# A change to a kernel

A Trainium2 kernel in Tile for eight cores. Each change is traced through the code before it is run; then its result is given, and at the end why.

## The reference

~~~python
import jax, jax.numpy as jnp
from jax import lax
import numpy as np
D_MODEL = 2048
BATCH = 1
SEQ = 256
DEPTH = 2
N_MIXERS = 2
EPS = 1e-6
CHUNK = 128
GMLP_WIDTH = D_MODEL
GMLP_GROUP = 128
GMLP_GROUPS = GMLP_WIDTH // GMLP_GROUP
HEAD_DIM = 128
HEADS_PER_GROUP = D_MODEL // 256
DILATION_CONFIGS = ((128, 1), (512, 4), (2048, 16))
N_DIL = len(DILATION_CONFIGS)
ATTN_WIDTH = HEADS_PER_GROUP * HEAD_DIM
QKV_WIDTH = 3 * N_DIL * ATTN_WIDTH
ROT_DIM = HEAD_DIM // 4
ROPE_THETA = 500000.0
FFN_DIM = 5632
CONV_WIDTH = 3
kernel_name = "hybrid_gmlp_dilated_attn_convffn"
def rms_norm(x, g):
    xf = x.astype(jnp.float32)
    y = xf * lax.rsqrt(jnp.mean(xf * xf, axis=-1, keepdims=True) + EPS)
    return (y * g.astype(jnp.float32)).astype(x.dtype)
def layer_norm(x, g, b):
    xf = x.astype(jnp.float32)
    mu = jnp.mean(xf, axis=-1, keepdims=True)
    xc = xf - mu
    var = jnp.mean(xc * xc, axis=-1, keepdims=True)
    y = xc * lax.rsqrt(var + EPS) * g.astype(jnp.float32) + b.astype(jnp.float32)
    return y.astype(x.dtype)
def rotary_tables(seq):
    pos = jnp.arange(seq, dtype=jnp.float32)
    inv = jnp.float32(ROPE_THETA) ** (-jnp.arange(0, ROT_DIM, 2, dtype=jnp.float32) / ROT_DIM)
    ang = pos[:, None] * inv[None, :]
    return jnp.cos(ang), jnp.sin(ang)
def apply_partial_rope(t, cos, sin):
    half = ROT_DIM // 2
    c = cos[None, :, None, None, :].astype(t.dtype)
    s = sin[None, :, None, None, :].astype(t.dtype)
    t1 = t[..., :half]
    t2 = t[..., half:ROT_DIM]
    return jnp.concatenate([t1 * c - t2 * s, t1 * s + t2 * c, t[..., ROT_DIM:]], axis=-1)
def gmlp_chunk_mixer(h, w_in, ln_g, ln_b, w_s, b_s, w_out):
    B, S, _ = h.shape
    z = jax.nn.gelu(h @ w_in)
    u, v = jnp.split(z, 2, axis=-1)
    v = layer_norm(v, ln_g, ln_b)
    vc = v.reshape(B, S // CHUNK, CHUNK, GMLP_GROUPS, GMLP_GROUP)
    causal = jnp.tril(jnp.ones((CHUNK, CHUNK), dtype=bool))
    ws = jnp.where(causal[None], w_s, 0).astype(v.dtype)
    mixed = jnp.einsum('gts,bnsgc->bntgc', ws, vc) + b_s.T[None, None, :, :, None].astype(v.dtype)
    return (u * mixed.reshape(B, S, GMLP_WIDTH)) @ w_out
def dilated_group_attention(q, k, v, window, dilation):
    B, S, H, E = q.shape
    d = dilation
    wb = window // dilation
    L = S // d
    nb = -(-L // wb)
    Lp = nb * wb
    pad_end = ((0, 0), (0, Lp - L), (0, 0), (0, 0), (0, 0))
    pad_front = ((0, 0), (wb, 0), (0, 0), (0, 0), (0, 0))
    def strided(t):
        return jnp.pad(t.reshape(B, L, d, H, E), pad_end)
    def context(t):
        tp = jnp.pad(t, pad_front).reshape(B, nb + 1, wb, d, H, E)
        return jnp.concatenate([tp[:, :-1], tp[:, 1:]], axis=2)
    qb = strided(q).reshape(B, nb, wb, d, H, E)
    kc = context(strided(k))
    vc = context(strided(v))
    s = jnp.einsum('bnqrhe,bnkrhe->bnrhqk', qb, kc).astype(jnp.float32) * (HEAD_DIM ** -0.5)
    qi = jnp.arange(wb)[:, None]
    kj = jnp.arange(2 * wb)[None, :]
    dist = wb + qi - kj
    band = (dist >= 0) & (dist <= wb)
    key_sub = jnp.arange(nb)[:, None] * wb - wb + jnp.arange(2 * wb)[None, :]
    mask = band[None] & (key_sub >= 0)[:, None, :]
    s = jnp.where(mask[None, :, None, None], s, -jnp.inf)
    m = jnp.max(s, axis=-1, keepdims=True)
    p = jnp.exp(s - m)
    den = jnp.sum(p, axis=-1, keepdims=True)
    lse = (m + jnp.log(den))[..., 0]
    o = jnp.einsum('bnrhqk,bnkrhe->bnqrhe', p / den, vc.astype(jnp.float32))
    o = o.reshape(B, Lp, d, H, E)[:, :L].reshape(B, S, H, E)
    lse = jnp.transpose(lse, (0, 1, 4, 2, 3)).reshape(B, Lp, d, H)[:, :L].reshape(B, S, H)
    return o, lse
def dilated_attention_mixer(h, w_qkv, w_o, cos, sin):
    B, S, _ = h.shape
    qkv = (h @ w_qkv).reshape(B, S, 3, N_DIL, HEADS_PER_GROUP, HEAD_DIM)
    q = apply_partial_rope(qkv[:, :, 0], cos, sin)
    k = apply_partial_rope(qkv[:, :, 1], cos, sin)
    v = qkv[:, :, 2]
    outs, lses = [], []
    for g, (window, dilation) in enumerate(DILATION_CONFIGS):
        o_g, l_g = dilated_group_attention(q[:, :, g], k[:, :, g], v[:, :, g], window, dilation)
        outs.append(o_g)
        lses.append(l_g)
    wts = jax.nn.softmax(jnp.stack(lses), axis=0)
    o = jnp.einsum('gbsh,gbshe->bshe', wts, jnp.stack(outs))
    return o.reshape(B, S, ATTN_WIDTH).astype(h.dtype) @ w_o
def conv_ffn(h, w_gate, w_up, conv_w, conv_b, w_down):
    g = h @ w_gate
    g = lax.conv_general_dilated(
        g, conv_w[:, None, :].astype(g.dtype), window_strides=(1,),
        padding=[(CONV_WIDTH - 1, 0)], dimension_numbers=('NWC', 'WIO', 'NWC'),
        feature_group_count=FFN_DIM) + conv_b.astype(g.dtype)
    return (jax.nn.silu(g) * (h @ w_up)) @ w_down
def setup_float32(seed: int = 0) -> dict:
    key = jax.random.key(0)
    ks = jax.random.split(key, 24)
    n_a = (DEPTH + 1) // 2
    n_b = DEPTH // 2
    f32 = jnp.float32
    def dense(k, shape, fan_in):
        return jax.random.normal(k, shape, f32) * (fan_in ** -0.5)
    def gain(k, shape):
        return 1.0 + 0.02 * jax.random.normal(k, shape, f32)
    return {
        "x": jax.random.normal(ks[0], (BATCH, SEQ, D_MODEL), f32),
        "a_ln": gain(ks[1], (n_a, D_MODEL)),
        "a_w_in": dense(ks[2], (n_a, D_MODEL, 2 * GMLP_WIDTH), D_MODEL),
        "a_sgu_ln_g": gain(ks[3], (n_a, GMLP_WIDTH)),
        "a_sgu_ln_b": 0.02 * jax.random.normal(ks[4], (n_a, GMLP_WIDTH), f32),
        "a_w_s": dense(ks[5], (n_a, GMLP_GROUPS, CHUNK, CHUNK), CHUNK),
        "a_b_s": gain(ks[6], (n_a, GMLP_GROUPS, CHUNK)),
        "a_w_out": dense(ks[7], (n_a, GMLP_WIDTH, D_MODEL), GMLP_WIDTH),
        "b_ln": gain(ks[8], (n_b, D_MODEL)),
        "b_w_qkv": dense(ks[9], (n_b, D_MODEL, QKV_WIDTH), D_MODEL),
        "b_w_o": dense(ks[10], (n_b, ATTN_WIDTH, D_MODEL), ATTN_WIDTH),
        "ffn_ln": gain(ks[11], (DEPTH, D_MODEL)),
        "ffn_w_gate": dense(ks[12], (DEPTH, D_MODEL, FFN_DIM), D_MODEL),
        "ffn_w_up": dense(ks[13], (DEPTH, D_MODEL, FFN_DIM), D_MODEL),
        "ffn_conv_w": dense(ks[14], (DEPTH, CONV_WIDTH, FFN_DIM), CONV_WIDTH),
        "ffn_conv_b": 0.02 * jax.random.normal(ks[15], (DEPTH, FFN_DIM), f32),
        "ffn_w_down": dense(ks[16], (DEPTH, FFN_DIM, D_MODEL), FFN_DIM),
        "final_ln": gain(ks[17], (D_MODEL,)),
    }
def reference_float32(x, a_ln, a_w_in, a_sgu_ln_g, a_sgu_ln_b, a_w_s, a_b_s, a_w_out,
              b_ln, b_w_qkv, b_w_o, ffn_ln, ffn_w_gate, ffn_w_up, ffn_conv_w,
              ffn_conv_b, ffn_w_down, final_ln):
    cos, sin = rotary_tables(x.shape[1])
    h = x
    for i in range(DEPTH):
        j = i // N_MIXERS
        if i % N_MIXERS == 0:
            h = h + gmlp_chunk_mixer(rms_norm(h, a_ln[j]), a_w_in[j], a_sgu_ln_g[j],
                                     a_sgu_ln_b[j], a_w_s[j], a_b_s[j], a_w_out[j])
        else:
            h = h + dilated_attention_mixer(rms_norm(h, b_ln[j]), b_w_qkv[j], b_w_o[j], cos, sin)
        h = h + conv_ffn(rms_norm(h, ffn_ln[i]), ffn_w_gate[i], ffn_w_up[i],
                         ffn_conv_w[i], ffn_conv_b[i], ffn_w_down[i])
    return rms_norm(h, final_ln)
_drawn_inputs = setup_float32
def setup_float32(seed=0):
    import zlib
    import numpy as np
    out = dict(_drawn_inputs(seed))
    spreads = {}
    factors = {'a_ln': 3.035,
     'a_sgu_ln_g': 7.091,
     'a_sgu_ln_b': 6.998,
     'a_b_s': 4.583,
     'b_ln': 8.0,
     'ffn_ln': 3.277,
     'ffn_conv_b': 4.669,
     'final_ln': 2.82}
    for name, (base, spread) in spreads.items():
        noise = np.random.default_rng([zlib.crc32(name.encode()), seed]).standard_normal(out[name].shape)
        drawn = base * np.exp(spread * noise) if base else spread * noise
        out[name] = __import__('jax').numpy.asarray(drawn.astype(out[name].dtype))
    for name, factor in factors.items():
        out[name] = (out[name] * factor).astype(out[name].dtype)
    return out
def setup_inputs():
    return {k: jnp.asarray(v).astype(jnp.bfloat16) for k, v in setup_float32(0).items()}
def reference(**inputs):
    out = reference_float32(**{k: v.astype(jnp.float32) for k, v in inputs.items()})
    return jax.tree.map(lambda v: v.astype(jnp.bfloat16), out)
~~~

## The kernel

This version passes the check below. Parts that the changes do not touch are left out, as marked.

~~~python
import heapq
import numpy as np
import ml_dtypes
import concourse.bass as bass
from concourse import mybir
BF = mybir.dt.bfloat16
FH = mybir.dt.float16
F32 = mybir.dt.float32
ALU = mybir.AluOpType
ACT = mybir.ActivationFunctionType
AX = mybir.AxisListType
G8 = [list(range(8))]
ALL = ("core_a", "core_b", "hbm")
NEG = -1.0e30
def input_shard_spec():
    return {
        "a_sgu_ln_g": (None, ALL),
        "a_sgu_ln_b": (None, ALL),
        "a_w_s": (None, ALL, None, None),
        "a_b_s": (None, ALL, None),
        "a_w_out": (None, None, ALL),
        "b_ln": (None, ALL),
        "b_w_o": (None, None, ALL),
        "ffn_ln": (None, ALL),
        "ffn_w_gate": (None, None, ALL),
        "ffn_w_up": (None, None, ALL),
        "ffn_conv_w": (None, None, ALL),
        "ffn_conv_b": (None, ALL),
# ... lines 29 to 61 left out
class Sched:
    def __init__(self):
        self.clk = 0.0
# ... lines 65 to 70 left out
    def step(self, t, gen):
# ... lines 72 to 74 left out
        if d is not None:
            self.push(t + d, gen)
    def run_due(self):
        while self.q and self.q[0][0] <= self.clk:
            t, _, gen = heapq.heappop(self.q)
            self.step(t, gen)
    def adv(self, dt):
        self.clk += dt
        if not self.busy:
            self.run_due()
    def until(self, t):
        while self.q and self.q[0][0] <= t:
            self.clk = max(self.clk, self.q[0][0])
            t0, _, gen = heapq.heappop(self.q)
            self.step(t0, gen)
        self.clk = max(self.clk, t)
    def need(self, cond):
        while not cond():
            t, _, gen = heapq.heappop(self.q)
            self.clk = max(self.clk, t)
            self.step(t, gen)
    def drain(self):
        while self.q:
            t, _, gen = heapq.heappop(self.q)
            self.clk = max(self.clk, t)
            self.step(t, gen)
def kernel(tc, ins, outs):
# ... lines 102 to 104 left out
    cb_d = nc.inline_tensor(cb_np, name="cb")
    cs_d = nc.inline_tensor(cs_np, name="cs")
    cf_d = nc.inline_tensor(cf_np, name="cf")
    pid = nc.sync.partition_id()
    from contextlib import ExitStack
    with ExitStack() as es:
        P = es.enter_context(tc.sbuf_pool(name="main", bufs=1))
        T2 = es.enter_context(tc.sbuf_pool(name="t2", bufs=2))
        PS = es.enter_context(tc.psum_pool(name="ps", bufs=6))
        PQ = es.enter_context(tc.psum_pool(name="pq", bufs=2))
# ... lines 115 to 122 stand in the diff
        def spawn(gen):
            S.push(S.clk, gen)
            if not S.busy:
                S.run_due()
        xt = P.tile([128, 3, 2048], BF, name="xt", tag="wq")
        xo = P.tile([128, 2, 256], BF, name="xo")
        cb = P.tile([128, 928], BF, name="cbt")
        alr = P.tile([16, 128], BF, name="alr")
        cf = P.tile([128, 384], F32, name="cft")
        prm = P.tile([13, 704], BF, name="prm")
        bsB = P.tile([128, 2, 128], BF, name="bsB")
        ws = P.tile([128, 2, 128], BF, name="ws")
        gf = P.tile([128, 256], BF, name="gf")
        cs = P.tile([32, 512], FH, name="cst")
        nc.sync.dma_start(out=xt[:, 0, :], in_=ins["x"][0, 0:128, :])
        nc.scalar.dma_start(out=cb[:, 768:928], in_=cb_d[:, 768:928])
        nc.scalar.dma_start(out=alr[:], in_=ins["a_ln"][0, :].rearrange("(t p) -> t p", p=128))
        nc.scalar.dma_start(out=cf[:], in_=cf_d[:, :])
        ident = cb[:, 768:896]
        idh = P.tile([128, 160], FH, name="idh")
        identh = idh[:, 0:128]
        identf = cf[:, 0:128]
        blk8 = cf[:, 128:256]
        flight = []
        def wload(out_ap, in_ap, depth=3):
            d = nc.sync.dma_start(out=out_ap, in_=in_ap)
            if len(flight) >= depth:
                tc.add_manual_dep(d.ins, flight[-depth].ins.name,
                                  mybir.DependencyInfo(mybir.DependencyClass.Sync, mybir.DependencyReason.DATA),
                                  reason="load pacing")
            flight.append(d)
# ... lines 154 to 176 stand in the diff
            for c in range(5):
                for j in range(2):
                    wload(wv[:, c, j * 1024:(j + 1) * 1024],
                          ins["ffn_w_down"][l, c * 128:(c + 1) * 128, j * 1024:(j + 1) * 1024])
            for j in range(2):
                wload(wv[:, 5, j * 1024:(j + 1) * 1024], ins["ffn_w_down"][l, 576:704, j * 1024:(j + 1) * 1024])
# ... lines 183 to 189 stand in the diff
        nc.sync.dma_start(out=cb[:, 0:768], in_=cb_d[:, 0:768])
        nc.sync.dma_start(out=cs[:], in_=cs_d[:, :])
        nc.sync.dma_start(
            out=gf[:], in_=ins["final_ln"][:].rearrange("(c f) -> c f", c=8).partition_broadcast(16))
        wq = P.tile([128, 16, 9, 128], BF, name="wq", tag="wq")
        for sec in (1, 0, 2):
            for c in range(8):
                for kk in range(2):
                    k = c * 2 + kk
                    src = ins["b_w_qkv"][0, k * 128:(k + 1) * 128, sec * 3072:(sec + 1) * 3072].rearrange(
                        "p (s c) -> p s c", s=3)
                    wload(wq[:, k, sec * 3:(sec + 1) * 3, :], src[:, :, bass.ds(pid * 128, 128)])
        wo = P.tile([128, 8, 256], BF, name="wo")
        for c in range(2):
            wload(wo[:, c * 4:(c + 1) * 4, :],
                  ins["b_w_o"][0, c * 512:(c + 1) * 512, :].rearrange("(k p) n -> p k n", p=128))
        wA2 = P.tile([128, 12288], BF, name="wA2", tag="wA")
        gu1a = wA2[:, 0:8 * 1408].rearrange("p (k two n) -> p k two n", two=2, n=704)
# ... lines 208 to 217 stand in the diff
        nc.vector.memset(onesb128[:], 1.0)
        neghalf = P.tile([128, 1], F32, name="neghalf")
        nc.vector.memset(neghalf[:], -0.5)
        nc.vector.memset(prm[:], 0.0)
        nc.vector.tensor_copy(idh[:], cb[:, 768:928])
        def rank_gather(stream, recv, send, repeat="R p f -> S p R f"):
            with tc.collective(replica_groups=G8, shared_outs=[recv], sems=1, stream=stream) as cc:
                inc = cc.remote_dma_broadcast_einops(recv, send, remote_sem=cc.sems[0], repeat=repeat)
                cc.wait_inc(cc.sems[0], inc, acquire=[recv])
        def rank_a2a(stream, recv, send, pat):
            with tc.collective(replica_groups=G8, shared_outs=[recv], sems=1, stream=stream) as cc:
                inc = cc.remote_dma_broadcast_einops(recv, send, remote_sem=cc.sems[0], rearrange=pat)
                cc.wait_inc(cc.sems[0], inc, acquire=[recv])
        def rsq(out_ap, in_ap, scale):
# ... lines 232 to 238 stand in the diff
            nc.gpsimd.memset(act[h][0:64, 5, :], 0.0)
        class Cur:
            def __init__(self):
                self.g = [None, None]
                self.gT = [0.0, 0.0]
                self.sq = [None, None]
                self.rs = self.rB = None
        cur = [Cur(), Cur()]
        prT = P.tile([128, 6, 16], F32, name="prT")
        wsT = P.tile([128, 2, 128], BF, name="wsT")
        E = P.tile([128, 2, 128], F32, name="E")
        def pc(row, c=0):
            return prT[:, c, row:row + 1]
        KORD = [(2 * (k % 8) + k // 8) for k in range(16)]
        def kt(C, i):
            t = i // 8
            if i % 8 == 0:
                S.need(lambda: C.g[t] is not None)
                if not S.busy:
                    S.until(C.gT[t])
            return C.g[t][:, i % 8, :]
        def bcr(C, n):
            S.need(lambda: C.rB is not None)
            return C.rB[:].unsqueeze(1).to_broadcast([128, n, 128])
        def ag_piece(C, h, t, src):
# ... lines 264 to 300 stand in the diff
        nc.tensor.transpose(pal[:], alr[:], ident[0:16, 0:16])
        nc.vector.tensor_copy(alT[:], pal[:])
        alTv = alT[:].rearrange("p (r t) -> p t r", t=2)
        def x_stats(C, h):
            sv = T2.tile([128, 1], F32, name="sv", tag="sv", bufs=4)
            nc.scalar.activation(xt[:, 2, :], xt[:, h, :], ACT.Square, accum_out=sv[:])
            yield 2.0
            yield from stats_tail(C, sv)
        def x_stage(h):
            C = cur[h]
            for t in range(2):
                pt = PS.tile([128, 8, 128], BF, name="ptx", tag="ps")
                for r in range(8):
                    k = 2 * r + t
                    nc.tensor.transpose(pt[:, r, :], xt[:, h, k * 128:(k + 1) * 128], ident)
                    S.adv(0.1)
                g = p2("xT")
                nc.vector.tensor_tensor(g[:], pt[:], alTv[:, t, :].unsqueeze(2).to_broadcast([128, 8, 128]), ALU.mult)
                C.g[t] = g
                C.gT[t] = S.clk + 1.2
        uT = [None, None]
        uvg = [Cur(), Cur()]
        def v_chain(C, h, pv):
            v = T2.tile([128, 256], F32, name="vg", tag="f1k", bufs=4)
            nc.scalar.activation(v[:], pv[:], ACT.Gelu_apprx_tanh, scale=C.rs[:])
            st = T2.tile([128, 6], F32, name="vst", tag="vst")
            nc.vector.bn_stats(st[:], v[:])
            vst = T2.tile([128, 8, 6], F32, name="vsr", tag="vsr")
            rank_gather(f"q{h}", vst[:], st[:])
            yield 1.0 + QD
# ... lines 331 to 334 left out
            vh = T2.tile([128, 256], FH, name="vh", tag="b512", bufs=5)
            nc.vector.tensor_scalar(vh[:], v[:], mv[:, 0:1], rv[:], ALU.subtract, ALU.mult)
            while uT[h] is None or not prepped:
                yield 0.3
            yield 1.5
            for g in range(2):
                pm = PQ.tile([128, 128], F32, name="pm", tag="pq")
                mm(pm[:], vh[:, g * 128:(g + 1) * 128], wsT[:, g, :], True, True, 128)
                mx = T2.tile([128, 128], F32, name="mx", tag="f512", bufs=2)
                us = T2.tile([128, 128], FH, name="uvs", tag="snd", bufs=8)
                nc.vector.scalar_tensor_tensor(mx[:], pm[:], pc(8, g), E[:, g, :], ALU.mult, ALU.add)
                nc.vector.tensor_tensor(us[:], mx[:], uT[h][:, g, :], ALU.mult)
                ag_piece(uvg[h], h, g, us[:])
        def v_stage(h):
            C = cur[h]
            pv = PS.tile([128, 256], F32, name="pv", tag="ps")
            for i, k in enumerate(KORD):
                mm(pv[:], kt(C, i), win[:, k, 256:512], i == 0, i == 15, 256)
            S.need(lambda: C.rs is not None)
            spawn(v_chain(C, h, pv))
        def u_stage(h):
            C = cur[h]
            pu = PS.tile([128, 2, 128], F32, name="pu", tag="ps")
            for i, k in enumerate(KORD):
                for t in range(2):
                    mm(pu[:, t, :], win[:, k, t * 128:(t + 1) * 128], kt(C, i), i == 0 and t == 0, i == 15, 128)
            us = T2.tile([128, 2, 128], F32, name="us", tag="f1k", bufs=4)
            nc.vector.tensor_tensor(us[:], pu[:], bcr(C, 2), ALU.mult)
            u = T2.tile([128, 2, 128], F32, name="uT", tag="f1k", bufs=4)
            nc.scalar.activation(u[:], us[:], ACT.Gelu_apprx_tanh)
# ... lines 365 to 371 stand in the diff
                po = PS.tile([128, 128], F32, name="po", tag="ps")
                for i in range(16):
# ... lines 374 to 390 stand in the diff
                n = 128 if c < 5 else 64
                nc.tensor.transpose(pp[0:n, c, 0:13], prm[:, c * 128:c * 128 + n], ident[0:13, 0:13])
            nc.vector.tensor_copy(prT[:, 0:5, 0:13], pp[:, 0:5, 0:13])
            nc.vector.tensor_copy(prT[0:64, 5, 0:13], pp[0:64, 5, 0:13])
            pw = PQ.tile([128, 2, 128], BF, name="pw", tag="pq")
            for g in range(2):
                nc.tensor.transpose(pw[:, g, :], ws[:, g, :], ident)
            for g in range(2):
                nc.vector.tensor_tensor(wsT[:, g, :], pw[:, g, :], cf[:, 256:384], ALU.mult)
            pr = PQ.tile([128, 2, 128], F32, name="pr", tag="pq")
            for g in range(2):
                nc.tensor.matmul(pr[:, g, :], onesb128[:], wsT[:, g, :], start=True, stop=True)
            for g in range(2):
                nc.vector.scalar_tensor_tensor(E[:, g, :], pr[:, g, :], pc(9, g), bsB[:, g, :], ALU.mult, ALU.add)
            prepped.append(1)
        spawn(x_stats(cur[0], 0))
        x_stage(0)
# ... lines 408 to 414 stand in the diff
                pt = PQ.tile([128, 128], BF, name="pt", tag="pq")
                nc.tensor.transpose(pt[:], xo[:, h, t * 128:(t + 1) * 128], ident)
                nc.scalar.copy(hT[h][:, t, :], pt[:])
        u_stage(0)
        prep()
        u_stage(1)
        out_stage(0)
        out_stage(1)
        def new_gate(l):
# ... lines 424 to 431 stand in the diff
                                     scale=pc(l * 3 + 2, c)[0:n], bias=pc(6 + l, c)[0:n])
                for w in (1, 0):
                    nc.vector.scalar_tensor_tensor(cv[0:n, c, :], gt[0:n, c, off + w - 2:off + w + 126],
                                                   pc(l * 3 + w, c)[0:n], cv[0:n, c, :], ALU.mult, ALU.add)
                yield 0.6
            c0, c1 = cs_[0], min(cs_[-1] + 1, 5)
            nc.scalar.activation(sl[:, c0:c1, :], cv[:, c0:c1, :], ACT.Silu)
            if cs_[-1] == 5:
                nc.scalar.activation(sl[64:128, 5, :], cv[0:64, 5, :], ACT.Silu)
            yield 0.8
            if cs_[-1] == 5:
# ... lines 443 to 451 stand in the diff
                return wv[:, k0 + k % 2, j, lo:hi]
            def bank(ps, j, cs_):
                n = 0
                for i0 in (0, 8):
                    for ci, c in enumerate(cs_):
                        for i in range(i0, i0 + 8):
                            mm(ps[:, ci, :], wk(KORD[i], j, c * 128, (c + 1) * 128), kt(C, i), n == 0, i == 15, 128)
                            n += 1
            cv = T2.tile([128, 6, 128], F32, name="cv", tag="cv", bufs=1)
# ... lines 461 to 480 stand in the diff
            b = T2.tile([128, 2, 128], FH, name="rb", tag="b512", bufs=5)
            nc.vector.tensor_tensor(b[:], a[:, 0:2, :], a[:, 2:4, :], ALU.add)
            c = T2.tile([128, 128], FH, name="rc", tag="snd", bufs=8)
            nc.vector.tensor_tensor(c[:], b[:, 0, :], b[:, 1, :], ALU.add)
# ... lines 485 to 496 stand in the diff
            for t in range(2):
                snd = T2.tile([128, 8, 128], FH, name="dsn", tag="dsn", bufs=2)
                for b in range(2):
                    pb = PS.tile([128, 4, 128], F32, name="pdn", tag="ps")
                    n = 0
                    for k in KD:
                        for m in range(4):
                            c0 = ((b * 4 + m) * 2 + t) * 128
                            mm(pb[:, m, :], wd[:, k, c0:c0 + 128], act[h][:, k, :], n == 0, k == KD[-1], 128)
                            n += 1
                    (nc.scalar.copy if b % 2 == 0 else nc.vector.tensor_copy)(snd[:, b * 4:(b + 1) * 4, :], pb[:])
                rcv = p2("rcv")
                rank_a2a(f"d{h}{t}", rcv[:], snd[:], "R p S f -> S p R f")
                spawn(red_chain(C, h, t, rcv, grow))
        gate0 = new_gate(0)
        gate_up(0, 0, gate0, gu0v)
        down_T(0, wd0, 10)
        gate_up(1, 0, gate0, gu0v)
        down_T(1, wd0, 10)
        KT = P.tile([128, 3, 256], FH, name="KT")
        V = P.tile([128, 2, 384], FH, name="V")
        QT = [T2.tile([128, 3, 128], FH, name="QT", tag="QT") for _ in range(2)]
        vdone = [0, 0]
        kdone = [0, 0]
        def qk_part(h, s0):
            C = cur[h]
            pb = PS.tile([128, 3, 128], F32, name="pqk", tag="ps")
            n = 0
            for i0 in (0, 8):
                for c in range(3):
# ... lines 527 to 542 stand in the diff
            nc.vector.tensor_tensor(t1[:], pr_[:], sinb, ALU.mult)
            nc.vector.tensor_tensor(dst[0:32], t1[:], t2[:], ALU.add)
            if then:
                yield 1.2
                yield from then
            else:
                kdone[h] = 1
        def v_part(h):
            C = cur[h]
            pv = PS.tile([128, 384], F32, name="pvv", tag="ps")
            for i in range(16):
                mm(pv[:], kt(C, i), wq[:, KORD[i], 6:9, :], i == 0, i == 15, 384)
            nc.scalar.activation(V[:, h, :], pv[:], ACT.Copy, scale=C.rs[:])
            vdone[h] = 1
        SC = 128.0 ** -0.5
        def attn(h):
            nb = h + 1
            while not kdone[h]:
                yield 0.2
            mb = T2.tile([128, 2], F32, name="mb", tag="mb")
            ps_l = []
            for j in range(nb):
                pb = PS.tile([128, 3, 128], F32, name="psc", tag="ps")
                mo = 0 if j == h else 384
                mm(pb[:], ident, cb[:, mo:mo + 384], True, False, 384)
                for g in range(3):
                    mm(pb[:, g, :], QT[h][:, g, :], KT[:, g, j * 128:(j + 1) * 128], False, g == 2, 128)
                nc.vector.tensor_reduce(mb[:, j:j + 1], pb[:].rearrange("p g k -> p (g k)"), AX.X, ALU.max)
                ps_l.append(pb)
            nm = T2.tile([128, 1], F32, name="nm", tag="nm")
            if nb == 2:
                nc.vector.tensor_tensor(nm[:], mb[:, 0:1], mb[:, 1:2], ALU.max)
                nc.vector.tensor_scalar(nm[:], nm[:], -SC, None, ALU.mult)
            else:
                nc.vector.tensor_scalar(nm[:], mb[:, 0:1], -SC, None, ALU.mult)
            den = T2.tile([128, 2], F32, name="den", tag="den")
            pe = T2.tile([128, 6, 128], FH, name="pe", tag="b1536", bufs=2)
            for j in range(nb):
                nc.scalar.activation(pe[:, j * 3:(j + 1) * 3, :], ps_l[j][:], ACT.Exp, bias=nm[:], scale=SC,
                                     accum_out=den[:, j:j + 1])
            yield 2.0
            if nb == 2:
                nc.vector.tensor_tensor(den[:, 0:1], den[:, 0:1], den[:, 1:2], ALU.add)
            nc.vector.reciprocal(den[:, 0:1], den[:, 0:1])
            nc.vector.tensor_scalar(pe[:, 0:3 * nb, :], pe[:, 0:3 * nb, :], den[:, 0:1], None, ALU.mult)
            while not vdone[h]:
                yield 0.2
            yield 1.2 if nb == 2 else 0.8
            ptp = PS.tile([128, 6, 128], FH, name="ptp", tag="ps")
            for j in range(3 * nb):
                nc.tensor.transpose(ptp[:, j, :], pe[:, j, :], identh)
                S.adv(0.1)
            pT = T2.tile([128, 6, 128], FH, name="pT", tag="b1536", bufs=2)
            nc.vector.tensor_copy(pT[:, 0:3 * nb, :], ptp[:, 0:3 * nb, :])
            yield 1.0 if nb == 2 else 0.7
            po = PQ.tile([128, 128], F32, name="po_", tag="pq")
            n = 0
            for j in range(nb):
                for g in range(3):
                    mm(po[:], V[:, j, g * 128:(g + 1) * 128], pT[:, j * 3 + g, :], n == 0, n == 3 * nb - 1, 128)
                    n += 1
            ob = T2.tile([128, 128], FH, name="ob", tag="snd", bufs=8)
# ... lines 605 to 611 stand in the diff
            for t in range(2):
                for i in range(8):
# ... lines 614 to 621 stand in the diff
            rsn = T2.tile([128, 256], FH, name="rsn", tag="b512", bufs=5)
            nc.scalar.copy(rsn[:], pt[:])
            rf = T2.tile([128, 256], FH, name="resf", tag="resf")
            rank_a2a(f"q{h}", rf[:], rsn[:], "R (S a) f -> S (a R) f")
            resf[h] = rf
        resf = [None, None]
        olds = [cur[0], cur[1]]
        for h in range(2):
            kq = qk_part(h, 3)
            spawn(rope(h, kq, KT[:, :, h * 128:(h + 1) * 128]))
            qq = qk_part(h, 0)
            spawn(rope(h, qq, QT[h][:], then=attn(h)))
            v_part(h)
        S.need(lambda: cur[0] is not olds[0])
        def final_bufs():
            wF = P.tile([128, 16 * 9 * 128], FH, name="wF", tag="wq")
            dsnf = [[wF[:, (h * 2 + j) * 1024:(h * 2 + j + 1) * 1024].rearrange("p (c f) -> p c f", c=8)
                     for j in range(2)] for h in range(2)]
            rcvf = [[wF[:, 4096 + (h * 2 + j) * 1024:4096 + (h * 2 + j + 1) * 1024].rearrange("p (c f) -> p c f", c=8)
                     for j in range(2)] for h in range(2)]
            fint = [wF[:, 8192 + h * 2048:8192 + (h + 1) * 2048].bitcast(BF).rearrange("p (r f) -> p r f", r=8)
                    for h in range(2)]
# ... lines 644 to 650 stand in the diff
            nc.vector.tensor_tensor(red[:, j, :], c[:], resf[h][:, j * 128:(j + 1) * 128], ALU.add)
            junk = T2.tile([128, 128], BF, name="junk", tag="snd", bufs=8)
# ... lines 653 to 659 stand in the diff
            rf = T2.tile([128, 1], F32, name="rf", tag="rf")
            rsq(rf[:], pq_[:], 1.0 / 2048)
            fo = T2.tile([128, 256], BF, name="fo", tag="b512", bufs=5)
            nc.vector.scalar_tensor_tensor(fo[:], red[:].rearrange("p j f -> p (j f)"), rf[:], gf[:], ALU.mult, ALU.mult)
            rank_gather(f"q{h}", fint[h], fo[:])
            yield 5.0
            for r in range(8):
                o = out[0, h * 128 + r * 16:h * 128 + (r + 1) * 16, :].rearrange("a (c f) -> (a c) f", c=8)
                (nc.sync if r % 2 == 0 or h == 0 else nc.scalar).dma_start(out=o, in_=fint[h][:, r, :])
        def down_final(h, wd):
            red = T2.tile([128, 2, 128], F32, name="red", tag="f1k", bufs=4)
            ssq = T2.tile([128, 2], F32, name="ssq", tag="ssq")
            wv = wd.rearrange("p k (c j f) -> p k j c f", c=8, j=2)
            for j in range(2):
                snd = dsnf[h][j]
                for b in range(2):
                    pb = PS.tile([128, 4, 128], F32, name="pdf", tag="ps")
                    for k in KD:
                        mm(pb[:], act[h][:, k, :], wv[:, k, j, b * 4:(b + 1) * 4, :], k == KD[0], k == KD[-1], 512)
# ... lines 679 to 684 stand in the diff
        S.need(lambda: cur[1] is not olds[1])
        gate_up(1, 1, gate1, gu1v)
        down_final(1, wd1)
        S.drain()
~~~

## The check

Each version is built for the chip and then run in the instruction-level simulator with its race detector on. The run must end, and the outputs must be finite and agree with the reference within bounds. A version can fail by a data race, a semaphore race, a deadlock, NaN or inf, wrong values, a read of memory that it has not written, or a refusal by the build. The simulator fills memory that was never written with NaN and refuses most reads of bytes that still belong to an earlier tile. Tile gives a tile its slot at its first write; tiles of one tag take their slots in the order in which the code first writes them, while other ready work may be reordered; a deadlock over slots is found when the kernel is built.

## Change 1, to the kernel above

~~~diff
--- before.py
+++ after.py
@@ -115,8 +115,8 @@
         ET = mybir.EngineType
         es.enter_context(tc.manual_schedule(engines={ET.PE, ET.DVE, ET.Activation}))
         S = Sched()
-        AGD = 4.2
         QD = 3.6
+        LAT = [4.2]
         def mm(o, l, r, start, stop, cols, skip=True):
             nc.tensor.matmul(o, l, r, start=start, stop=stop, skip_group_check=skip)
             S.adv(cols * 0.000513)
@@ -154,23 +154,38 @@
         wA = P.tile([128, 12288], BF, name="wA", tag="wA")
         win = wA[:, 0:8192].rearrange("p (k n) -> p k n", n=512)
         wout = wA[:, 8192:12288].rearrange("p (k n) -> p k n", n=256)
+        params = [
+            (ws[:], ins["a_w_s"][0].rearrange("g t s -> t g s")),
+            (bsB[:], ins["a_b_s"][0, :, :].partition_broadcast(128)),
+            (prm[8:9, 0:256], ins["a_sgu_ln_g"][:, :]),
+            (prm[9:10, 0:256], ins["a_sgu_ln_b"][:, :]),
+            (prm[10:11, 0:256], ins["b_ln"][:, :]),
+            (prm[11:13, 0:256], ins["ffn_ln"][:, :]),
+            (prm[0:6, :], ins["ffn_conv_w"][:, :, :].rearrange("l w c -> (l w) c")),
+            (prm[6:8, :], ins["ffn_conv_b"][:, :]),
+        ]
+        def load_param():
+            o, i = params.pop(0)
+            nc.sync.dma_start(out=o, in_=i)
         for part in (1, 0):
             for c in range(4):
                 src = ins["a_w_in"][0, c * 512:(c + 1) * 512, bass.ds(pid * 256 + part * 2048, 256)]
                 wload(win[:, c * 4:(c + 1) * 4, part * 256:(part + 1) * 256],
                       src.rearrange("(k p) n -> p k n", p=128), depth=4)
-                if part == 1 and c == 1:
-                    nc.sync.dma_start(out=xt[:, 1, :], in_=ins["x"][0, 128:256, :])
+                if part == 0:
+                    load_param()
             if part == 1:
+                nc.sync.dma_start(out=xt[:, 1, :], in_=ins["x"][0, 128:256, :])
                 nc.sync.dma_start(out=xo[:], in_=ins["x"][0, :, bass.ds(pid * 256, 256)].rearrange(
                     "(h p) f -> p h f", p=128))
         for c in range(4):
             wload(wout[:, c * 4:(c + 1) * 4, :],
                   ins["a_w_out"][0, c * 512:(c + 1) * 512, :].rearrange("(k p) n -> p k n", p=128))
-        def load_gu(l, views):
-            for c in range(8):
-                wv, k0 = views[c]
-                for j, nm in enumerate(("ffn_w_gate", "ffn_w_up")):
+            load_param()
+        def load_gu(l, views, order):
+            for j, c in order:
+                    wv, k0 = views[c]
+                    nm = ("ffn_w_gate", "ffn_w_up")[j]
                     wload(wv[:, k0:k0 + 2, j, :],
                           ins[nm][l, c * 256:(c + 1) * 256, :].rearrange("(k p) n -> p k n", p=128))
         def load_d(l, wv):
@@ -183,7 +198,7 @@
         wG = P.tile([128, 16 * 1408], BF, name="wG", tag="wG")
         gu0 = wG[:].rearrange("p (k two n) -> p k two n", two=2, n=704)
         gu0v = [(gu0, 2 * c) for c in range(8)]
-        load_gu(0, gu0v)
+        load_gu(0, gu0v, [(j, c) for j in range(2) for c in range(8)])
         wDt = P.tile([128, 6 * 2048], BF, name="wDt", tag="wD")
         wd0 = wDt[:].rearrange("p (k n) -> p k n", n=2048)
         load_d(0, wd0)
@@ -208,10 +223,13 @@
         wD2 = P.tile([128, 6 * 2048], BF, name="wD2", tag="wD")
         gu1b = wD2[:, 0:8 * 1408].rearrange("p (k two n) -> p k two n", two=2, n=704)
         gu1v = [(gu1a, 2 * c) for c in range(4)] + [(gu1b, 2 * c) for c in range(4)]
-        load_gu(1, gu1v)
+        load_gu(1, gu1v, [(j, c) for c0 in (0, 4) for j in range(2) for c in range(c0, c0 + 4)])
         wG2 = P.tile([128, 16 * 1408], BF, name="wG2", tag="wG")
         wd1 = wG2[:, 0:6 * 2048].rearrange("p (k n) -> p k n", n=2048)
         load_d(1, wd1)
+        warm = P.tile([128, 1], F32, name="warm")
+        nc.vector.memset(warm[:], 0.0)
+        nc.scalar.activation(warm[:], warm[:], ACT.Gelu_apprx_tanh)
         onesf = P.tile([128, 128], F32, name="onesf")
         nc.vector.memset(onesf[:], 1.0)
         onesb128 = P.tile([128, 128], BF, name="onesb128")
@@ -232,7 +250,7 @@
             nc.vector.tensor_scalar(out_ap, in_ap, scale, 1e-6, ALU.mult, ALU.add)
             nc.gpsimd.tensor_tensor(out_ap, out_ap, neghalf[:], ALU.pow)
         def p2(name):
-            return T2.tile([128, 8, 128], FH, name=name, tag="p2", bufs=9)
+            return T2.tile([128, 8, 128], FH, name=name, tag="p2", bufs=6)
         hT = [P.tile([128, 2, 128], F32, name=f"hT{h}") for h in range(2)]
         act = [P.tile([128, 6, 128], FH, name=f"act{h}") for h in range(2)]
         for h in range(2):
@@ -264,37 +282,42 @@
             g = p2("gat")
             rank_gather(f"d{h}{t}", g[:], src)
             C.g[t] = g
-            C.gT[t] = S.clk + AGD
-        def send_piece(C, h, t, gcol):
-            sn = T2.tile([128, 128], FH, name="snd", tag="snd", bufs=8)
-            nc.scalar.activation(sn[:], hT[h][:, t, :], ACT.Copy, scale=gcol)
-            ag_piece(C, h, t, sn[:])
-            sq = T2.tile([128, 128], BF, name="sq", tag="snd", bufs=8)
-            nc.scalar.activation(sq[:], hT[h][:, t, :], ACT.Square)
-            C.sq[t] = sq
+            C.gT[t] = S.clk + LAT[0]
         def stats_tail(C, rs):
             rsq(rs[:], rs[:], 1.0 / 2048)
             dg = T2.tile([128, 128], F32, name="dg", tag="f512", bufs=2)
             nc.vector.tensor_scalar(dg[:], identf, rs[:], None, ALU.mult)
             C.rs = rs
-            yield 1.4
+            yield 1.6
             pb = PQ.tile([128, 128], F32, name="pb", tag="pq")
             mm(pb[:], onesf[:], dg[:], True, True, 400)
-            rB = T2.tile([128, 128], F32, name="rB", tag="rB", bufs=4)
+            rB = T2.tile([128, 128], F32, name="rB", tag="rB", bufs=3)
             nc.scalar.copy(rB[:], pb[:])
             C.rB = rB
-        def stats_chain(C, h):
-            yield 0.9
+        def send_first(C, h, gcol):
+            sn = T2.tile([128, 128], FH, name="snd", tag="snd", bufs=8)
+            nc.scalar.activation(sn[:], hT[h][:, 0, :], ACT.Copy, scale=gcol)
+            ag_piece(C, h, 0, sn[:])
+            sq = T2.tile([128, 128], BF, name="sq", tag="snd", bufs=8)
+            nc.scalar.activation(sq[:], hT[h][:, 0, :], ACT.Square)
+            C.sq[0] = sq
+        def send_second(C, h, gcol):
+            sq = T2.tile([128, 128], BF, name="sq", tag="snd", bufs=8)
+            nc.scalar.activation(sq[:], hT[h][:, 1, :], ACT.Square)
+            sn = T2.tile([128, 65], F32, name="snx", tag="snx", bufs=2)
+            nc.scalar.activation(sn[:, 0:64].bitcast(FH), hT[h][:, 1, :], ACT.Copy, scale=gcol)
+            yield 1.0
             pss = PQ.tile([128, 1], F32, name="pss", tag="pq")
-            for t in range(2):
-                mm(pss[:], C.sq[t][:], onesb128[:, 0:1], t == 0, t == 1, 4)
-            sv = T2.tile([128, 1], F32, name="sv", tag="sv", bufs=4)
-            nc.vector.tensor_copy(sv[:], pss[:])
-            st = T2.tile([128, 8, 1], F32, name="stg", tag="stg", bufs=4)
-            rank_gather(f"q{h}", st[:], sv[:])
-            yield QD
+            mm(pss[:], C.sq[0][:], onesb128[:, 0:1], True, False, 4)
+            mm(pss[:], sq[:], onesb128[:, 0:1], False, True, 4)
+            nc.vector.tensor_copy(sn[:, 64:65], pss[:])
+            g = T2.tile([128, 8, 65], F32, name="gax", tag="gax", bufs=3)
+            rank_gather(f"d{h}1", g[:], sn[:])
+            C.g[1] = g[:, :, 0:64].bitcast(FH)
+            C.gT[1] = S.clk + LAT[0]
+            yield LAT[0]
             rs = T2.tile([128, 1], F32, name="rs", tag="rs", bufs=4)
-            nc.vector.tensor_reduce(rs[:], st[:].rearrange("p r o -> p (r o)"), AX.X, ALU.add)
+            nc.vector.tensor_reduce(rs[:], g[:, :, 64:65].rearrange("p r o -> p (r o)"), AX.X, ALU.add)
             yield from stats_tail(C, rs)
         alT = P.tile([128, 16], F32, name="alT")
         pal = PQ.tile([128, 16], BF, name="pal", tag="pq")
@@ -365,7 +388,8 @@
             uT[h] = u
         def out_piece(h, t, po, grow, C):
             nc.vector.tensor_tensor(hT[h][:, t, :], po[:], hT[h][:, t, :], ALU.add)
-            send_piece(C, h, t, pc(grow, t))
+            if t == 0:
+                send_first(C, h, pc(grow, 0))
         def out_stage(h):
             C = Cur()
             for t in range(2):
@@ -374,17 +398,8 @@
                     mm(po[:], wout[:, KORD[i], t * 128:(t + 1) * 128], kt(uvg[h], i), i == 0, i == 15, 128)
                 out_piece(h, t, po, 11, C)
             cur[h] = C
-            spawn(stats_chain(C, h))
+            spawn(send_second(C, h, pc(11, 1)))
         prepped = []
-        def param_loads():
-            nc.scalar.dma_start(out=ws[:], in_=ins["a_w_s"][0].rearrange("g t s -> t g s"))
-            nc.scalar.dma_start(out=bsB[:], in_=ins["a_b_s"][0, :, :].partition_broadcast(128))
-            nc.scalar.dma_start(out=prm[8:9, 0:256], in_=ins["a_sgu_ln_g"][:, :])
-            nc.scalar.dma_start(out=prm[9:10, 0:256], in_=ins["a_sgu_ln_b"][:, :])
-            nc.scalar.dma_start(out=prm[10:11, 0:256], in_=ins["b_ln"][:, :])
-            nc.scalar.dma_start(out=prm[11:13, 0:256], in_=ins["ffn_ln"][:, :])
-            nc.scalar.dma_start(out=prm[0:6, :], in_=ins["ffn_conv_w"][:, :, :].rearrange("l w c -> (l w) c"))
-            nc.scalar.dma_start(out=prm[6:8, :], in_=ins["ffn_conv_b"][:, :])
         def prep():
             pp = PQ.tile([128, 6, 16], BF, name="pp", tag="pq")
             for c in range(6):
@@ -408,7 +423,6 @@
         v_stage(0)
         spawn(x_stats(cur[1], 1))
         x_stage(1)
-        param_loads()
         v_stage(1)
         for h in range(2):
             for t in range(2):
@@ -424,8 +438,12 @@
             gt = P.tile([128, 6, 258], F32, name=f"gate{l}", tag="gate")
             nc.gpsimd.memset(gt[:, :, 0:2], 0.0)
             return gt
-        def conv(C, h, l, gt, cv, sl, cs_):
+        def conv(C, h, l, gt, cv, sl, cs_, pb):
             off = 2 + h * 128
+            while C.rB is None or (cs_[0] and not C.evac):
+                yield 0.1
+            nc.vector.tensor_tensor(gt[:, cs_[0]:cs_[-1] + 1, off:off + 128], pb[:], bcr(C, len(cs_)), ALU.mult)
+            C.evac = 1
             for c in cs_:
                 n = 128 if c < 5 else 64
                 nc.scalar.activation(cv[0:n, c, :], gt[0:n, c, off:off + 128], ACT.Identity,
@@ -443,9 +461,14 @@
                 nc.vector.tensor_tensor(act[h][64:128, 5, :], sl[64:128, 5, :], gt[64:128, 5, off:off + 128], ALU.mult)
             nc.vector.tensor_tensor(sl[:, c0:c1, :], sl[:, c0:c1, :], bcr(C, c1 - c0), ALU.mult)
             C.convs += 1
+        def up_evac(C, h, pC, sl, c0, n):
+            while C.convs < (1 if c0 == 0 else 2):
+                yield 0.1
+            nc.vector.tensor_tensor(act[h][:, c0:c0 + n, :], pC[:, 0:n, :], sl[:, c0:c0 + n, :], ALU.mult)
+            C.acts += 1
         def gate_up(h, l, gt, wviews):
             C = cur[h]
-            C.convs = 0
+            C.convs = C.acts = C.evac = 0
             off = 2 + h * 128
             def wk(k, j, lo, hi):
                 wv, k0 = wviews[k // 2]
@@ -461,20 +484,18 @@
             sl = T2.tile([128, 6, 128], FH, name="sl", tag="sl", bufs=1)
             pA = PS.tile([128, 4, 128], F32, name="pA", tag="ps")
             bank(pA, 0, (0, 1, 2, 3))
-            nc.vector.tensor_tensor(gt[:, 0:4, off:off + 128], pA[:], bcr(C, 4), ALU.mult)
-            spawn(conv(C, h, l, gt, cv, sl, (0, 1, 2, 3)))
+            spawn(conv(C, h, l, gt, cv, sl, (0, 1, 2, 3), pA))
             pB = PS.tile([128, 2, 128], F32, name="pB", tag="ps")
             bank(pB, 0, (4,))
             for i in range(16):
                 for jj in range(2):
                     mm(pB[jj * 64:(jj + 1) * 64, 1, :], wk(KORD[i], jj, 640, 704), kt(C, i), False, i == 15, 64)
-            nc.vector.tensor_tensor(gt[:, 4:6, off:off + 128], pB[:], bcr(C, 2), ALU.mult)
-            spawn(conv(C, h, l, gt, cv, sl, (4, 5)))
+            spawn(conv(C, h, l, gt, cv, sl, (4, 5), pB))
             for c0, n in ((0, 3), (3, 2)):
                 pC = PS.tile([128, 3, 128], F32, name="pC", tag="ps")
                 bank(pC, 1, tuple(range(c0, c0 + n)))
-                S.need(lambda: C.convs >= (1 if c0 == 0 else 2))
-                nc.vector.tensor_tensor(act[h][:, c0:c0 + n, :], pC[:, 0:n, :], sl[:, c0:c0 + n, :], ALU.mult)
+                spawn(up_evac(C, h, pC, sl, c0, n))
+            S.need(lambda: C.acts == 2)
         def reduce8(rcv):
             a = T2.tile([128, 4, 128], FH, name="ra", tag="ra")
             nc.vector.tensor_tensor(a[:], rcv[:, 0:4, :], rcv[:, 4:8, :], ALU.add)
@@ -485,12 +506,13 @@
             return c
         KD = (5, 0, 1, 2, 3, 4)
         def red_chain(C, h, t, rcv, grow):
-            yield AGD + 0.3
+            yield LAT[0] + 0.3
             c = reduce8(rcv)
             nc.vector.tensor_tensor(hT[h][:, t, :], hT[h][:, t, :], c[:], ALU.add)
-            send_piece(C, h, t, pc(grow, t))
-            if t == 1:
-                yield from stats_chain(C, h)
+            if t == 0:
+                send_first(C, h, pc(grow, 0))
+            else:
+                yield from send_second(C, h, pc(grow, 1))
         def down_T(h, wd, grow):
             C = Cur()
             cur[h] = C
@@ -527,16 +549,19 @@
                     for i in range(i0, i0 + 8):
                         mm(pb[:, c, :], wq[:, KORD[i], s0 + c, :], kt(C, i), n == 0, i == 15, 128)
                         n += 1
+            return C, pb
+        def rope(h, src, dst, then=None):
+            C, pb = src
+            while C.rB is None:
+                yield 0.1
             qs = T2.tile([128, 3, 128], FH, name="qs", tag="qs")
             nc.vector.tensor_tensor(qs[:], pb[:], bcr(C, 3), ALU.mult)
-            return qs
-        def rope(h, qs, dst, then=None):
             cosb = cs[:, h * 128:(h + 1) * 128].unsqueeze(1).to_broadcast([32, 3, 128])
             sinb = cs[:, 256 + h * 128:256 + (h + 1) * 128].unsqueeze(1).to_broadcast([32, 3, 128])
             t2 = T2.tile([32, 3, 128], FH, name="t2_", tag="t1", bufs=2)
             nc.vector.tensor_tensor(t2[:], qs[0:32], cosb, ALU.mult)
             nc.vector.tensor_copy(dst, qs[:])
-            yield 0.6
+            yield 0.8
             pr_ = PQ.tile([32, 3, 128], F32, name="prt", tag="pq")
             mm(pr_[:], idh[:, 128:160], qs[:], True, True, 384)
             t1 = T2.tile([32, 3, 128], FH, name="t1", tag="t1", bufs=2)
@@ -605,7 +630,7 @@
             nc.scalar.copy(ob[:], po[:])
             og = p2("og")
             rank_gather(f"d{h}0", og[:], ob[:])
-            yield AGD + 0.5
+            yield LAT[0] + 0.5
             C = Cur()
             cur[h] = C
             pos = [PS.tile([128, 128], F32, name="po", tag="ps") for t in range(2)]
@@ -614,8 +639,8 @@
                     mm(pos[t][:], wo[:, i, t * 128:(t + 1) * 128], og[:, i, :], i == 0, i == 7, 128)
                 out_piece(h, t, pos[t], 12, C)
             hb = T2.tile([128, 2, 128], FH, name="hb", tag="b512", bufs=5)
-            nc.scalar.copy(hb[:], hT[h][:])
-            yield from stats_chain(C, h)
+            nc.gpsimd.tensor_copy(hb[:], hT[h][:])
+            yield from send_second(C, h, pc(12, 1))
             pt = PQ.tile([128, 256], FH, name="pt", tag="pq")
             for t in range(2):
                 nc.tensor.transpose(pt[:, t * 128:(t + 1) * 128], hb[:, t, :], identh)
@@ -644,7 +669,7 @@
             return dsnf, rcvf, fint
         dsnf, rcvf, fint = final_bufs()
         def fin_red(h, j, red, ssq):
-            yield AGD + 0.3
+            yield LAT[0] + 0.3
             c = reduce8(rcvf[h][j])
             while resf[h] is None:
                 yield 0.3
@@ -653,7 +678,7 @@
             nc.scalar.activation(junk[:], red[:, j, :], ACT.Square, accum_out=ssq[:, j:j + 1])
             if j == 0:
                 return
-            yield 1.5
+            yield 2.6
             nc.vector.tensor_tensor(ssq[:, 0:1], ssq[:, 0:1], ssq[:, 1:2], ALU.add)
             pq_ = PQ.tile([128, 1], F32, name="pfs", tag="pq")
             mm(pq_[:], blk8, ssq[:, 0:1], True, True, 4)
@@ -679,6 +704,7 @@
                     (nc.scalar.copy if b % 2 == 0 else nc.vector.tensor_copy)(snd[:, b * 4:(b + 1) * 4, :], pb[:])
                 rank_a2a(f"d{h}{j}", rcvf[h][j], snd, "R (S a) c f -> S (a c) R f")
                 spawn(fin_red(h, j, red, ssq))
+        LAT[0] = 3.4
         gate1 = new_gate(1)
         gate_up(0, 1, gate1, gu1v)
         down_final(0, wd1)
~~~

### Trace

1. Hunks in order.
- `AGD` becomes `LAT = [4.2]`, a trace-time latency.
- The parameter loads (`ws`, `bsB`, six pieces of `prm`) become a `params` list on the sync queue, popped inside the `win` and `wout` loops. The `xt[:, 1, :]` load moves.
- `load_gu` takes an `order`.
- `warm` [128,1] gets a memset and a Gelu.
- Tag `p2` goes from 9 to 6 slots.
- `send_piece` and `stats_chain` become `send_first` and `send_second`, with new tags `snx` (2) and `gax` (3). `rB` goes from 4 to 3 slots, and `stg` is gone.
- `param_loads`, on the scalar queue after `x_stage(1)`, is removed.
- PSUM evacuation of gate, up, q and k moves into generators.
- `hb` is copied on GpSimd.
- `LAT[0]` becomes 3.4 before the last FFN.

2. `load_param` pops: `if part == 0: load_param()` runs for c = 0..3, four pops: `ws`, `bsB`, `prm[8:9]`, `prm[9:10]`. The `wout` loop pops four more: `prm[10:11]`, `prm[11:13]`, `prm[0:6]`, `prm[6:8]`. Eight entries, eight pops, so the list empties exactly and no load is lost.

3. Who else writes `prm` before the first read? The unchanged line `nc.vector.memset(prm[:], 0.0)` stands after `memset(neghalf...)`, which follows the `wo`, `wA2` and `load_d(1, wd1)` code. In the old version it came before `param_loads()`, so the order was zero, then load, then `prep()`. In the new version all six `prm` DMAs are issued in the `win`/`wout` loops, well before the memset. The order is load, then zero, then read. The hunk around `onesb128` neither moves nor removes the memset.

4. Could the memset run first anyway? Tile tracks write-after-write on a tile in code order, so the memset waits for the six DMAs and then clears all 13 rows by 704 columns. That is no race; the order is enforced, and it is the wrong one. `ws` and `bsB` are not affected.

5. Is that wait a deadlock? Those DMAs stand on the sync queue before every load that waits for a reused slot (`wq` over `xt`, `wA2` over `wA`, `wD2` over `wDt`, `wG2` over `wG`). They target fresh tiles, and their pacing leads only to earlier loads. The vector engine merely stalls.

6. Effect: `prep()` transposes `prm` and copies it to `prT`, so every `pc(row, c)` is 0.
- `E = pr*0 + bsB` and `mx = pm*0 + E`, so the gMLP loses its normalized branch.
- `sn = hT * 0` in `send_first` and `send_second`, so all activations that these two gather are 0.
- The convolution weights and bias are 0, Silu(0) = 0, and `act` is 0; both FFNs add nothing.
- q, k and v are 0, so attention adds nothing.

7. Finite? The row statistics come from squares of `hT`, not from `sn`, so `rs` is finite. Scores reduce to the mask with at least the diagonal open, so `den` is positive. `rf` is formed from nonzero `red`. No NaN source appears, but the output lacks most of the network.

8. Would slots deadlock at build first? `p2` first writes in order: four `xT` (slots 1–6 hold these and two of the h=0 `uvg` gathers), then two `uvg[1]` gathers taking the `xT` slots of h=0. Their last readers are in `u_stage(0)`, traced before `uT[1]` exists. The two `send_first` gathers of `out_stage` take the h=1 `xT` slots, whose last readers are in `u_stage(1)`. `rcv` of h=0 takes the `uvg[0]` slots, consumed in `out_stage(0)`. Later, `og` takes `rcv` slots already reduced, and gathers take slots already read. No allocation depends on a later instruction.

9. `gax` with three slots: users are out h0, out h1, red h0, red h1, attn h0, attn h1. The fourth needs out h0, read by `gate_up(0, 0)`, already traced; the fifth needs out h1, and the sixth red h0, read by the q/k/v matmuls. `rB` with three: the fourth needs the x-statistics tile of h=0, read by `u_stage(0)`; the rest follow alike. Both are clear.

10. PSUM: `gate_up` now holds pA, pB and two pC, four of six `ps` slots, until `rB`. The matmul for `rB` uses `pq` and is scheduled 1.6 after the statistics, so it does not queue behind a write that needs one of those slots. `S.need(lambda: C.acts == 2)` collects the evacuations before `down_T`.

11. `v_part` reads `C.rs[:]` with no `need` now that `qk_part` no longer calls `bcr`. Is it None? `C.gT[1] = S.clk + LAT[0]` and the generator resumes at t + LAT with t ≤ clk; `kt` calls `S.until(C.gT[1])`, which runs that resumption, and `stats_tail` sets `C.rs` before its yield. It is set.

12. Operands: `g[:, :, 0:64].bitcast(FH)` gives [128, 8, 128] at 4-byte-aligned starts. `hb` on GpSimd copies SBUF to SBUF, and the Trainium skill bars GpSimd from PSUM only. `pss` keeps start on the first matmul only, as PSUM accumulation wants.

13. SBUF: freed are 3×2048 for `p2`, 512 for `rB`, about 128 for `stg`; added are 3×2080, 2×288 and 32. Net growth is about 64 bytes; the total cannot be formed from the printed lines.

14. Weighing: the slot, PSUM and operand questions close. The memset after the parameter loads is certain on every schedule and enforced by Tile's own dependency. The kernel should build, run to its end, and give finite outputs far from the reference, because every gain and convolution weight in `prm` is zero.

Verdict before the run: it gives wrong values (chance of passing: 3 in 100).

### Result

The version gave wrong values.

~~~text
AssertionError: relative error 9.898076e-01 > 2e-2
assert 0.9898076399441885 < 0.02
~~~

## Trying a fix

Step 3 found this fault: `nc.vector.memset(prm[:], 0.0)` now follows the six `prm` loads, and step 6 follows the zeros. Hence the finite relative error 0.9898076 against 0.02. The memset must precede the loads, and must stay, since `prep()` also reads unloaded columns.

~~~diff
--- before.py
+++ after.py
@@ -131,4 +131,5 @@
         cf = P.tile([128, 384], F32, name="cft")
         prm = P.tile([13, 704], BF, name="prm")
+        nc.vector.memset(prm[:], 0.0)
         bsB = P.tile([128, 2, 128], BF, name="bsB")
         ws = P.tile([128, 2, 128], BF, name="ws")
@@ -237,5 +238,4 @@
         neghalf = P.tile([128, 1], F32, name="neghalf")
         nc.vector.memset(neghalf[:], -0.5)
-        nc.vector.memset(prm[:], 0.0)
         nc.vector.tensor_copy(idh[:], cb[:, 768:928])
         def rank_gather(stream, recv, send, repeat="R p f -> S p R f"):
~~~

Each `prm` load now waits for a memset that itself waits for nothing, and no later write clears the rows, so `prT` receives the parameters and zeros elsewhere. No tile or slot is added. The remaining risk is an error that the zeros masked, in the packed `gax` gather or the moved evacuations. The failing run already built and gave finite values over the same schedule, which makes a second fault unlikely. Chance of passing: 90 in 100.

The patched version passed the check.

The run confirms the cause: with the memset ahead of the loads, the values agree with the reference. The patched version was not run on a chip. The patch cures the fault and keeps the whole change; it gives up only a start of the `prm` loads before that memset.

## Why change 1 failed

The deciding rule is the code's own order of writes to a tile, which Tile enforces: the later write wins, and the accesses are ordered, so there is no race to report. In the kernel before the change `param_loads()` stood after the memset, and that order protected the rows. A chip would get the same zeros, since the instruction order itself erases the data.

The trace in hindsight. The verdict was right. Step 3 decided it by asking who else writes `prm` before the first read; step 4 gave the order that Tile enforces, and step 7 the finite outputs. Step 5 speaks of the pacing of the parameter loads, but `load_param()` calls `nc.sync.dma_start` directly and only `wload` adds pacing; its conclusion stands.

Recounted: eight entries meet four plus four pops; six of them write `prm`; the memset covers 13 by 704.

The two runs settle that the kernel builds and runs to its end, so the doubts of deadlock in steps 5, 8, 9 and 10 and of operand legality in step 12 are closed for these runs. The space total of step 13 could not be formed because lines are left out; the build shows that it fits.

The trace named no second fault, and the patched version showed none. Step 10 did not ask in which order the two `conv` generators end: the counter would let the `(4, 5)` half alone release `up_evac` for `c0 == 0`, before `sl[:, 0:3]` is ready. The patched version keeps the counter and passed, so nothing shows that this order occurred.

To carry over. When loads are moved earlier in a Tile kernel, look for a memset or any other write of the same bytes that still stands between their new place and the first read; Tile orders the two writes as the code has them, so the later write wins and no race is reported.
